# A change to a kernel

A Trainium2 kernel in Tile for eight cores. Each change is traced through the code before it is run; then its result is given, and at the end why.

## The inputs

From the reference program:

~~~python
D_MODEL = 1024
BATCH = 1
SEQ = 4096
DEPTH = 1
HEAD_DIM = 64
MIX_WIDTH = D_MODEL
ATTN_WIDTH = MIX_WIDTH // 2
ATTN_Q_HEADS = ATTN_WIDTH // HEAD_DIM
ATTN_KV_HEADS = 2
KV_WIDTH = ATTN_KV_HEADS * HEAD_DIM
WINDOW = 128
ATTN_BLOCK = 128
RWKV_WIDTH = MIX_WIDTH // 4
RWKV_HEADS = RWKV_WIDTH // HEAD_DIM
DECAY_LORA = 64
ICLR_LORA = 64
RWKV_LN_EPS = 64e-5
GLA_VAL_WIDTH = MIX_WIDTH // 4
GLA_HEADS = 4
GLA_VAL_DIM = GLA_VAL_WIDTH // GLA_HEADS
GLA_KEY_WIDTH = GLA_VAL_WIDTH // 2
GLA_KEY_DIM = GLA_KEY_WIDTH // GLA_HEADS
GLA_GATE_LORA = 16
GLA_GATE_NORMALIZER = 16.0
GLA_CHUNK = 64
IN_SPLITS = (ATTN_WIDTH, KV_WIDTH, KV_WIDTH, ATTN_WIDTH,
             3 * RWKV_WIDTH, RWKV_WIDTH,
             GLA_KEY_WIDTH, GLA_KEY_WIDTH, GLA_VAL_WIDTH, GLA_VAL_WIDTH)
IN_WIDTH = 2 * ATTN_WIDTH + 2 * KV_WIDTH + 4 * RWKV_WIDTH + 2 * GLA_KEY_WIDTH + 2 * GLA_VAL_WIDTH
NORM_EPS = 1e-6
kernel_name = "hybrid_swa_rwkv7_gla_parallel_heads"
~~~

The reference program's inputs, by name, type and shape, before any split over the cores:

~~~text
x: bfloat16 [1, 4096, 1024]
c: bfloat16 [1, 1024]
ada_w: bfloat16 [1, 1024, 3072]
ada_b: bfloat16 [1, 3072]
norm_pre: bfloat16 [1, 1024]
norm_post: bfloat16 [1, 1024]
w_in: bfloat16 [1, 1024, 3072]
w_out: bfloat16 [1, 1024, 1024]
attn_sinks: bfloat16 [1, 8]
rwkv_mu_rkv: bfloat16 [1, 768]
rwkv_mu_w: bfloat16 [1, 1024]
rwkv_mu_a: bfloat16 [1, 1024]
rwkv_w0: bfloat16 [1, 256]
rwkv_w1: bfloat16 [1, 1024, 64]
rwkv_w2: bfloat16 [1, 64, 256]
rwkv_a0: bfloat16 [1, 256]
rwkv_a1: bfloat16 [1, 1024, 64]
rwkv_a2: bfloat16 [1, 64, 256]
rwkv_k_k: bfloat16 [1, 256]
rwkv_k_a: bfloat16 [1, 256]
rwkv_r_k: bfloat16 [1, 4, 64]
rwkv_ln_w: bfloat16 [1, 256]
rwkv_ln_b: bfloat16 [1, 256]
gla_gk1: bfloat16 [1, 1024, 16]
gla_gk2: bfloat16 [1, 16, 128]
gla_gk_b: bfloat16 [1, 128]
gla_norm_w: bfloat16 [1, 64]
~~~

## The kernel

This version passes the check below. Parts that the changes do not touch are left out, as marked.

~~~python
import numpy as np
import ml_dtypes
from concourse import mybir, bass
from concourse.libnrt import (
    PhysicalAddress,
    get_dma_mask_from_physical,
    logical_to_physical_core_id,
)
BF = mybir.dt.bfloat16
F32 = mybir.dt.float32
U16 = mybir.dt.uint16
A = mybir.AluOpType
# ... lines 13 to 19 left out
def _constants():
    t = np.arange(128)
    ident = np.eye(128)
    blk = (t[:, None] // 64 == t[None, :] // 64).astype(np.float64)
    center = ident - blk / 64.0
# ... lines 25 to 28 left out
    strict = (t64 < s64).astype(np.float64)
    ident2 = (t64 == s64).astype(np.float64)
    gram = np.concatenate([strict_t, incl_t] * 4, axis=1)
# ... lines 32 to 34 left out
    parts = dict(
        ident=ident,
        half_ident=0.5 * ident,
        blk=blk,
        half_blk=0.5 * blk,
        mean_blk=blk / 64.0,
        center=center,
        gram=gram,
        strict=strict,
        ident2=ident2,
# ... lines 45 to 51 left out
    return np.concatenate(list(parts.values()), axis=1).astype(NP_BF), offs
# ... lines 53 to 73 left out
def _per_core():
    tab = np.zeros((8, 128, 12), np.float32)
# ... lines 76 to 80 left out
def kernel(tc, ins, outs, dbg=None):
# ... lines 82 to 93 left out
    V, S, P, PE = nc.vector, nc.scalar, nc.gpsimd, nc.tensor
# ... lines 95 to 99 left out
    ):
        S.preload_act_table_set("natural_log_exp_and_others")
        def bank(tag):
            return gr.tile([128, 512], F32, name=tag, tag=tag, bufs=2 if tag[0] == "p" else 1)
        rot = [0]
        def lane():
            rot[0] = (rot[0] + 1) % 4
            return bank(f"l{rot[0]}")
        def after(later, earlier):
            tc.add_manual_dep(later.ins, earlier.ins.name, mybir.DependencyInfo(mybir.DependencyClass.NoSync, mybir.DependencyReason.DATA), reason="table order")
        share = {
            "sga0": "eplus0", "sga1": "eplus1", "sga2": "alpha0", "sga3": "alpha1", "A1G": "rrk",
# ... lines 112 to 114 left out
        def sb(shape, dt, name, pool=ap):
            return pool.tile(shape, dt, name=name, tag=share.get(name, name))
        rows_a = sb([19, 128], BF, "rows_a")
        S.dma_start(out=rows_a[0:8, :], in_=ins["c"][0].rearrange("(r p) -> r p", p=128))
        S.dma_start(out=rows_a[8:16, :], in_=ins["norm_pre"][0].rearrange("(r p) -> r p", p=128))
        S.dma_start(out=rows_a[16:19, :], in_=ins["ada_b"][0].rearrange("(r p) -> r p", p=128))
        cst = sb([128, cst_np.shape[1]], BF, "cst")
        def C(name):
            o, n = offs[name]
            return cst[:, o : o + n]
# ... lines 125 to 127 left out
        for lo, hi in ((1280, 2048), (2304, 2816), (0, 768), (2048, 2304), (2816, 3072), (768, 1280)):
            W[lo, hi] = arena[:, apos : apos + 8 * (hi - lo)].rearrange("p (k n) -> p k n", k=8)
            apos += 8 * (hi - lo)
        def win(k, col, n):
            for (lo, hi), t in W.items():
                if lo <= col and col + n <= hi:
                    return t[:, k, col - lo : col - lo + n]
        xn = arena[:, 24576:29696].rearrange("p (i d) -> p i d", d=1024)
        TK = arena[:, 0:4096].rearrange("p (a i n) -> p a i n", a=2, i=4)
        X = arena[:, 4096:6144].rearrange("p (a i e n) -> p a i e n", a=2, i=4, e=2)
        GS = arena[:, 24576:28672].rearrange("p (a i n) -> p a i n", a=2, i=4)
# ... lines 139 to 144 left out
        xall = sb([128, 8, 450], BF, "xall")
        xall_f = xall[:].rearrange("p r n -> p (r n)")
# ... lines 147 to 153 left out
        tab = sb([128, 12], F32, "tab")
        nc.sync.dma_start(out=tab[:], in_=tab_d[bass.ds(pid, 1), :, :].rearrange("a p n -> (a p) n"))
# ... lines 156 to 160 left out
        def load_rows(t, base, names, eng):
            pos = 0
            for nm, n in names:
                src = ins[nm][0]
                if nm == "rwkv_r_k":
# ... lines 166 to 175 left out
        load_rows(rows_b, 0, (("gla_gk_b", 1), ("rwkv_mu_w", 8), ("rwkv_mu_a", 8), ("rwkv_mu_rkv", 6)), nc.sync)
        w_src = ins["w_in"][0].rearrange("(k p) n -> p k n", p=128)
        def load_w(lo, hi, eng):
            for (a, b), t in W.items():
                if a <= lo and hi <= b:
                    return eng.dma_start(out=t[:, :, lo - a : hi - a], in_=w_src[:, :, lo:hi])
        gk1 = sb([128, 8, 16], BF, "gk1")
        w2a = sb([128, 2, 256], BF, "w2a")
        V.memset(w2a[:], 0.0)
        gk2 = sb([16, 128], BF, "gk2")
        k_aug = sb([69, 2, 640], BF, "k_aug")
# ... lines 187 to 194 stand in the diff
        P.memset(Pst[:, :, 0, :], 0.0)
        Mbd = sb([128, 2, 128], BF, "Mbd")
        P.memset(Mbd[:], 0.0)
        SinBD = sb([128, 2, 128], BF, "SinBD")
        P.memset(SinBD[:], 0.0)
        SgBD = sb([128, 256], BF, "SgBD")
        P.memset(SgBD[:], 0.0)
        ones_c = sb([128, 128], BF, "ones_c")
        V.memset(ones_c[:], 1.0)
        ps = lane()[:].bitcast(BF)
        PE.transpose(ps[:, 0:19], rows_a[:], C("ident")[0:19, 0:19])
# ... lines 206 to 208 left out
        S.activation(ce[:], pva[:, 0:8], AF.Exp, scale=-1.0)
# ... lines 210 to 213 left out
        ps = lane()
# ... lines 215 to 223 left out
        def load(*a_, **k_):
            d = Q.dma_start(*a_, **k_)
            after(d, gate_dma)
        after(load_w(1536, 1792, Q), gate_dma)
# ... lines 228 to 233 left out
        load_rows(
            rows_c, NR1,
            (
                ("rwkv_k_k", 2), ("rwkv_w0", 2), ("rwkv_a0", 2), ("rwkv_k_a", 2), ("rwkv_r_k", 2), ("rwkv_ln_w", 2),
# ... lines 238 to 243 left out
        for lo, hi in ((1280, 1536), (1792, 2048), (2304, 2816), (2048, 2304), (2816, 3072), (768, 1280), (0, 768)):
            after(load_w(lo, hi, Q), gate_dma)
# ... lines 246 to 255 left out
        V.scalar_tensor_tensor(mod[:], ada[:, 8:16], 1.0, pva[:, 8:16], A.add, A.mult)
# ... lines 257 to 260 left out
        hT = sb([128, 8, 640], BF, "hT")
        for lo, hi in ((0, 2), (2, 5)):
            for i in range(lo, hi):
                src = xt[:, i, :] if i < 4 else xh
                if i % 2 == 0:
                    S.activation(xn[:, i, :], src, AF.Square, accum_out=ssx[:, i : i + 1])
                else:
                    after(V.tensor_tensor_reduce(xn[:, i, :], src, src, 1.0, 0.0, A.mult, A.add, ssx[:, i : i + 1]), mine_inst)
            S.activation(rsx[:, lo:hi], ssx[:, lo:hi], AF.Ln, scale=1.0 / 1024, bias=eps6[:])
            S.activation(rsx[:, lo:hi], rsx[:, lo:hi], AF.Exp, scale=-0.5)
            for i in range(lo, hi):
                src = xt[:, i, :] if i < 4 else xh
                V.tensor_scalar_mul(xn[:, i, :], src, rsx[:, i : i + 1])
        for k in range(8):
            ps = (bank(("pA", "pB")[k // 2 % 2]) if k < 4 else bank(f"l{k - 4}"))[:].bitcast(BF)
            for i in range(5):
                o = 0 if i == 4 else 128 + 128 * i
                PE.transpose(ps[:, o : o + 128], xn[:, i, 128 * k : 128 * k + 128], C("ident"))
            if k % 2 == 0:
                V.tensor_scalar(hT[:, k, :], ps[:, 0:640], mod[:, k : k + 1], ada[:, k : k + 1], A.mult, A.add)
            else:
                S.activation(hT[:, k, :], ps[:, 0:640], AF.Identity, scale=mod[:, k : k + 1], bias=ada[:, k : k + 1])
        V.tensor_scalar_mul(hT[:, :, 127:128], hT[:, :, 127:128], tab[:, 0:1])
        ps = lane()[:].bitcast(BF)
        PE.transpose(ps[:, 0:NR1], rows_b[:], C("ident")[0:NR1, 0:NR1])
        pvb = sb([128, NR1 + NR2], F32, "pvb")
        V.tensor_copy(pvb[:, 0:NR1], ps[:, 0:NR1])
        ps = lane()[:].bitcast(BF)
        PE.transpose(ps[:, 0:NR2], rows_c[:], C("ident")[0:NR2, 0:NR2])
        V.tensor_copy(pvb[:, NR1 : NR1 + NR2], ps[:, 0:NR2])
        def par(nm, j=0):
            o, n = rb[nm]
            return pvb[:, o + j : o + j + 1]
        def parn(nm):
            o, n = rb[nm]
            return pvb[:, o : o + n]
        omu = sb([128, 6], F32, "omu")
        V.tensor_scalar(omu[:], parn("rwkv_mu_rkv"), -1.0, 1.0, A.mult, A.add)
        hw0 = sb([128, 4], F32, "hw0")
        V.tensor_scalar_mul(hw0[:, 0:2], parn("rwkv_w0"), 0.5)
# ... lines 301 to 306 stand in the diff
        hln = sb([128, 5], F32, "hln")
        V.tensor_scalar_mul(hln[:, 0:2], parn("rwkv_ln_w"), 0.5)
        V.tensor_scalar_mul(hln[:, 2:4], parn("rwkv_ln_b"), 0.5)
        V.tensor_scalar_mul(hln[:, 4:5], parn("gla_norm_w"), 0.5)
        ngkb = sb([128, 1], F32, "ngkb")
        V.tensor_scalar_mul(ngkb[:], parn("gla_gk_b"), -1.0)
        for u, nm in enumerate(("rwkv_mu_w", "rwkv_mu_a")):
            o, n = rb[nm]
            sl = slice(64 * u, 64 * u + 64)
            P.tensor_tensor(lora_s[:, :, sl], lora1[:, :, sl], pvb[:, o : o + n].unsqueeze(2).to_broadcast([128, 8, 64]), A.mult)
        lora_m = lora1
        P.tensor_tensor(lora_m, lora1, lora_s, A.subtract)
        def project(col, n=128, rhs_lo=128, rhs_n=512):
            ps = bank("pA")
# ... lines 321 to 383 stand in the diff
        for k in range(8):
            PE.matmul(ps[:], lora_s[:, k, :], hT[:, k, 127:639], start=False, stop=k == 7)
# ... lines 386 to 543 stand in the diff
                V.scalar_tensor_tensor(Pst[:, p, ch + 1, :], ps[:, 0:128], Dall[:, p, ch : ch + 1], DBp[:, p, ch, :], A.mult, A.add)
        GT, Yloc = [], []
        xchg = sb([128, 450], BF, "xchg")
        for p in range(2):
# ... lines 548 to 554 stand in the diff
        ps = project(2304)
        gq = sb([128, 512], BF, "gq")
        S.activation(gq[:], ps[:], AF.Copy, scale=float(32.0**-0.5))
        ps_k = project(2432)
        Vg = sb([128, 4, 256], BF, "Vg")
        for i in range(4):
            ps = bank("pB")
            for k in range(8):
                PE.matmul(ps[:, 0:256], hT[:, k, 128 + 128 * i : 256 + 128 * i], win(k, 2560, 256), start=k == 0, stop=k == 7)
            S.copy(Vg[:, i, :], ps[:, 0:256])
        gb = sb([128, 512], F32, "gb")
        V.tensor_scalar_mul(gnz[:], gnz[:], -1.0 / 16.0)
        V.tensor_tensor_scan(gb[:], ones_c[:, 0:1].to_broadcast([128, 512]), gnz[:], 0.0, A.mult, A.add)
        P.memset(Zq, 0.0)
        gb4 = gb[:].rearrange("p (i t) -> p i t", t=128)
        gd = wk.tile([128, 512], F32, name="gd", tag="fB")[:].rearrange("p (i t) -> p i t", t=128)
        V.tensor_tensor(gd, gb4, gb4[:, :, 63:64].to_broadcast([128, 4, 128]), A.subtract)
        V.tensor_scalar(gd, gd, 80.0, -80.0, A.min, A.max)
        gep = wk.tile([128, 512], BF, name="gep", tag="bC")
        gem = wk.tile([128, 512], BF, name="gem", tag="bB")
        gef = sb([128, 512], BF, "gef")
        S.activation(gep[:], gd.rearrange("p i t -> p (i t)"), AF.Exp)
        S.activation(gem[:], gd.rearrange("p i t -> p (i t)"), AF.Exp, scale=-1.0)
        S.activation(gef[:], gb[:], AF.Exp)
# ... lines 579 to 584 left out
        S.activation(gde[:], gdd[:], AF.Exp)
        gkt = sb([128, 512], BF, "gkt")
        V.tensor_mul(gkt[:], ps_k[:], gem[:])
        for h in range(4):
            hs_ = slice(32 * h, 32 * h + 32)
            eng = V if h % 2 == 0 else P
            eng.tensor_mul(Zq[hs_, :, h, :], gq[hs_, :].rearrange("p (i t) -> p i t", t=128), gep[hs_, :].rearrange("p (i t) -> p i t", t=128))
# ... lines 592 to 594 left out
        ps_t = bank("pB")
        for i in range(4):
            tok = slice(128 * i, 128 * i + 128)
            PE.matmul(ps_t[:, tok], gkt[:, tok], C("ident"), start=True, stop=True)
        S.copy(ktok[:].rearrange("p i t -> p (i t)"), ps_t[:])
        for i in range(4):
            tok = slice(128 * i, 128 * i + 128)
            ps = bank("pB")
            PE.matmul(ps[:], gkt[:, tok], Zq[:, i, :, :].rearrange("p h t -> p (h t)"), start=True, stop=True)
            V.tensor_tensor(Gat[:, i, :].rearrange("p (h t) -> p h t", h=4), ps[:].rearrange("p (h t) -> p h t", h=4), C("causal_t").unsqueeze(1).to_broadcast([128, 4, 128]), A.mult)
        Rst = sb([128, 5, 64], BF, "Rst")
        Rf = sb([128, 64], F32, "Rf")
        for i in range(4):
            ps = bank("pB")
# ... lines 609 to 613 left out
            else:
                V.tensor_tensor(Rf[:], ps[:, 0:64], Rf[:], A.add)
# ... lines 616 to 621 left out
        for u in range(2):
            ps = bank("pB")
# ... lines 624 to 631 left out
        with tc.collective(replica_groups=GROUPS, shared_outs=[xall[:]], sems=1) as cc:
            inc = cc.remote_dma_broadcast_einops(xall[:], xchg[:], remote_sem=cc.sems[0], repeat="R p f -> S p R f")
            cc.wait_inc(cc.sems[0], inc, acquire=[xall[:]])
        for p in range(2):
            gp = bank("l2")
            yp = bank("l3")
            for ch in range(8):
                for e in range(2):
                    es = slice(64 * e, 64 * e + 64)
# ... lines 641 to 649 left out
        def gate(col, name):
            ps = project(col)
            th = wk.tile([128, 512], BF, name="gth", tag="bA")
            tanh(th[:], ps[:], scale=0.5)
            o = wk.tile([128, 512], BF, name=name, tag="bC") if name[:3] == "sgr" else sb([128, 512], BF, name)
            V.scalar_tensor_tensor(o[:], th[:], 1.0, ps[:], A.add, A.mult)
# ... lines 656 to 659 left out
        for lo, n in ((0, 128), (128, 512)):
            ps = project(512, 128, lo, n)
            for g in range(2):
                V.tensor_copy(k_aug[0:64, g, lo : lo + n], ps[64 * g : 64 * g + 64, 0:n])
        Va = sb([128, 5, 128], BF, "Va")
        for i in range(5):
            ps = bank("pA")
            for k in range(8):
                PE.matmul(ps[:, 0:128], hT[:, k, 128 * i : 128 * i + 128], win(k, 640, 128), start=k == 0, stop=k == 7)
            V.tensor_copy(Va[:, i, :], ps[:, 0:128])
        def q_proj(g):
            ps = project(128 * g)
            for e in range(2):
                S.activation(q_aug[0:64, 2 * g + e, :], ps[64 * e : 64 * e + 64, :], AF.Copy, scale=0.125)
# ... lines 674 to 679 left out
        V.tensor_copy(sk[0:8, :], C("ident")[0:8, 0:8])
        V.tensor_tensor(sk[0:8, :], sk[0:8, :], pvb[0:8, o : o + 1].to_broadcast([8, 8]), A.mult)
        ps = bank("pA")
        PE.matmul(ps[:, 0:8], ones_c[:], sk[:], start=True, stop=True)
        V.tensor_copy(sinks[:], ps[:, 0:8])
        mixT = hT[:].rearrange("p k t -> p (k t)")[:, 0:4096].rearrange("p (k t) -> p k t", k=8)
        def attend(i, g, ba, bb):
            cur = bank(ba)
            prv = bank(bb)
            for h4 in range(4):
                lq = q_aug[:, 4 * g + h4, 128 * i : 128 * i + 128]
                hs_ = slice(128 * h4, 128 * h4 + 128)
                PE.matmul(prv[:, hs_], lq, k_aug[:, g, 128 * i : 128 * i + 128], start=True, stop=True)
                PE.matmul(cur[:, hs_], lq, k_aug[:, g, 128 * i + 128 : 128 * i + 256], start=True, stop=True)
            V.copy_predicated(cur[:], prevm[:].rearrange("p h t -> p (h t)"), prv[:])
            nm = wk.tile([128, 4], F32, name="nm", tag="nm")
            V.tensor_reduce(nm[:], cur[:].rearrange("p (h t) -> p h t", h=4), AX.X, A.max)
            skg = sinks[:, 4 * g : 4 * g + 4]
            V.tensor_tensor(nm[:], nm[:], skg, A.max)
            es_ = wk.tile([128, 4], F32, name="es", tag="es")
            V.tensor_tensor(es_[:], skg, nm[:], A.subtract)
            V.tensor_scalar_mul(nm[:], nm[:], -1.0)
            S.activation(es_[:], es_[:], AF.Exp)
            rs = wk.tile([128, 4], F32, name="rs", tag="rs")
            Pm = wk.tile([128, 512], BF, name="Pm", tag="bA")[:].rearrange("p (h t) -> p h t", h=4)
            for h4 in range(4):
                hs_ = slice(128 * h4, 128 * h4 + 128)
                S.activation(Pm[:, h4, :], cur[:, hs_], AF.Exp, bias=nm[:, h4 : h4 + 1], accum_out=rs[:, h4 : h4 + 1])
            V.tensor_tensor(rs[:], rs[:], es_[:], A.add)
            V.reciprocal(rs[:], rs[:])
            dg = wk.tile([128, 512], BF, name="dg", tag="bC")[:].rearrange("p (h t) -> p h t", h=4)
            pt = bank(bb)
            for h4 in range(4):
                hs_ = slice(128 * h4, 128 * h4 + 128)
                V.tensor_scalar_mul(dg[:, h4, :], C("half_ident"), rs[:, h4 : h4 + 1])
                PE.matmul(pt[:, hs_], Pm[:, h4, :], dg[:, h4, :], start=True, stop=True)
            PT = wk.tile([128, 4, 128], BF, name="PT", tag="PT")
            S.copy(PT[:].rearrange("p h t -> p (h t)"), pt[:])
            PTc = wk.tile([128, 512], BF, name="PTc", tag="bB")[:].rearrange("p (h t) -> p h t", h=4)
            PTp = PT
            V.tensor_tensor(PTc, PT[:], C("causal_t").unsqueeze(1).to_broadcast([128, 4, 128]), A.mult)
            V.tensor_tensor(PTp[:], PT[:], PTc, A.subtract)
            op = bank(ba)
            for e in range(2):
                o = op[64 * e : 64 * e + 64, 0:256]
                PE.matmul(o, Va[:, i + 1, 64 * g : 64 * g + 64], PTc[:, e::2, :], start=True, stop=False)
                PE.matmul(o, Va[:, i, 64 * g : 64 * g + 64], PTp[:, e::2, :], start=False, stop=True)
            for u in range(2):
                V.tensor_tensor(sga[2 * g + u][:, 128 * i : 128 * i + 128], op[:, 128 * u : 128 * u + 128], sga[2 * g + u][:, 128 * i : 128 * i + 128], A.mult)
# ... lines 729 to 734 stand in the diff
        def tiles(ap_):
            return ap_.rearrange("p (i t) -> p i t", t=128)
        for p in range(2):
            sg = gate(2048 + 128 * p, f"sgr{p}")
            V.scalar_tensor_tensor(A2[:, :, p, :], tiles(bonus[p][:]), hln[:, 2 + p : 3 + p], tiles(sg[:]), A.add, A.mult)
            V.tensor_scalar_mul(A1G[:, :, p, :], tiles(sg[:]), hln[:, p : p + 1])
        for p in range(2):
            sg = gate(2816 + 128 * p, f"sgg{p}")
            V.tensor_scalar_mul(A1G[:, :, 2 + p, :], tiles(sg[:]), hln[:, 4:5])
        gg = sb([128, 8], F32, "gg")
        V.tensor_mul(gg[:], ada[:, 16:24], parn("norm_post"))
        gg_hi = sb([128, 8], BF, "gg_hi")
        gg_lo = sb([128, 8], BF, "gg_lo")
        V.tensor_copy(gg_hi[:], gg[:])
        V.tensor_sub(gg_lo[:], gg[:], gg_hi[:])
        gg_row = sb([128, 1024], BF, "gg_row")
        for hf in range(2):
            ps = bank("pA")
            for k in range(4):
                kk = 4 * hf + k
# ... lines 755 to 788 stand in the diff
        V.memset(epsg[:], 1e-5)
        xr = Z[:].rearrange("p a c z t -> p (a c z t)").rearrange("p (i d) -> p i d", i=4)
        nc.sync.dma_start(out=xr, in_=x[0, bass.ds(pid * 512, 512), :].rearrange("(i p) d -> p i d", p=128))
        ot = xr
        reload = S.preload_act_table_set("natural_log_exp_and_others")
        for t in tanhs:
            after(reload, t)
        def finish(i):
            tok = slice(128 * i, 128 * i + 128)
            yp = bank("pA")
            for u in range(4):
                o = yp[:, 128 * u : 128 * u + 128]
                if u < 2:
                    PE.matmul(o, SinBD[:, u, :], GT[u][:, tok], start=True, stop=False)
                    PE.matmul(o, C("ident"), Yloc[u][:, tok], start=False, stop=True)
                else:
                    PE.matmul(o, SgBD[:, 128 * (u - 2) : 128 * (u - 2) + 128], qg[:, tok], start=True, stop=False)
                    PE.matmul(o, C("ident"), Gloc[:, u - 2, tok], start=False, stop=True)
            ysq = wk.tile([128, 512], BF, name="ysq", tag="bA")
            S.activation(ysq[:], yp[:], AF.Square)
            mp = bank("pA")
            PE.matmul(mp[:], C("mean_blk"), ysq[:], start=True, stop=True)
            lr = wk.tile([128, 512], F32, name="lr", tag="fA")
            l1 = S.activation(lr[:, 0:256], mp[:, 0:256], AF.Ln, bias=epsr[:])
            after(l1, reload)
            S.activation(lr[:, 256:512], mp[:, 256:512], AF.Ln, bias=epsg[:])
            ri = wk.tile([128, 512], BF, name="ri", tag="bB")
            S.activation(ri[:], lr[:], AF.Exp, scale=-0.5)
            V.tensor_mul(ri[:], ri[:], A1G[:, i].rearrange("p u t -> p (u t)"))
            V.tensor_mul(ri[:, 0:256], yp[:, 0:256], ri[:, 0:256])
            V.tensor_mul(mixT[:, 6:8, tok], yp[:, 256:512].rearrange("p (u t) -> p u t", u=2), ri[:, 256:512].rearrange("p (u t) -> p u t", u=2))
            V.tensor_add(mixT[:, 4:6, tok], ri[:, 0:256].rearrange("p (u t) -> p u t", u=2), A2[:, i])
            yps = []
            s2 = wk.tile([128, 2], F32, name="s2", tag="s2")
            for hf in range(2):
                ps = bank("pB")
                for k in range(8):
                    PE.matmul(ps[:], sga[k][:, tok] if k < 4 else mixT[:, k, tok], w_out[:, k, 512 * hf : 512 * hf + 512], start=k == 0, stop=k == 7)
                jk = wk.tile([128, 512], BF, name="jk", tag="bB")
                S.activation(jk[:], ps[:], AF.Square, accum_out=s2[:, hf : hf + 1])
                yps.append(ps)
            s1 = wk.tile([128, 1], F32, name="s1", tag="s1")
            V.tensor_tensor(s1[:], s2[:, 0:1], s2[:, 1:2], A.add)
            S.activation(s1[:], s1[:], AF.Ln, scale=1.0 / 1024, bias=eps6[:])
            S.activation(s1[:], s1[:], AF.Exp, scale=-0.5)
            for hf in range(2):
                fs = slice(512 * hf, 512 * hf + 512)
                o1 = wk.tile([128, 512], BF, name="o1", tag="bC")
                S.activation(o1[:], yps[hf][:], AF.Copy, scale=s1[:])
# ... lines 838 to 842 left out
        attend(3, 1, "l2", "l3")
# ... lines 844 to 866 left out
~~~

## The check

Each version is built for the chip and then run in the instruction-level simulator with its race detector on. The run must end, and the outputs must be finite and agree with the reference within bounds. A version can fail by a data race, a semaphore race, a deadlock, NaN or inf, wrong values, a read of memory that it has not written, or a refusal by the build. The simulator fills memory that was never written with NaN and refuses most reads of bytes that still belong to an earlier tile. Tile gives a tile its slot at its first write; tiles of one tag take their slots in the order in which the code first writes them, while other ready work may be reordered; a deadlock over slots is found when the kernel is built. The race detector takes semaphore waits and drains, with what follows from them, as order. Queue order serves between TensorE's matmuls and transposes, except in the row-tile case below; on another engine it does not order a compute instruction's write after an earlier compute instruction's read, whatever the distance. It also counts as data races, when nothing orders them, two engines on one PSUM bank and 32-partition quadrant, reads included; two matmuls from different row tiles of one tiling mode into one bank and quadrant; and two Pool instructions in which different Q7 cores both read or both write the same 16 partitions, the cores being counted from each operand's start partition. A wait on an engine's compute instruction covers its earlier compute instructions. Most reads of SBUF or PSUM bytes last written under another tensor's name are refused, padding included.

## Change 1, to the kernel above

~~~diff
--- before.py
+++ after.py
@@ -187,8 +187,8 @@
         prevm = sb([128, 4, 128], U16, "prevm")
         Z = sb([128, 2, 8, 4, 64], BF, "Z")
         P.memset(Z[:], 0.0)
-        eprev = sb([128, 2, 8, 64], BF, "eprev")
-        P.memset(eprev[:, :, :, 0:1], 1.0)
+        epl = sb([128, 2, 8, 65], BF, "epl")
+        P.memset(epl[:, :, :, 0:1], 1.0)
         DBp = sb([128, 2, 8, 128], BF, "DBp")
         P.memset(DBp[:], 0.0)
         Pst = sb([128, 2, 9, 128], BF, "Pst")
@@ -301,6 +301,8 @@
         V.tensor_scalar_mul(hw0[:, 2:4], parn("rwkv_a0"), 0.5)
         nkk = sb([128, 2], F32, "nkk")
         V.tensor_scalar_mul(nkk[:], parn("rwkv_k_k"), -1.0)
+        hkk = sb([128, 2], F32, "hkk")
+        V.tensor_scalar_mul(hkk[:], parn("rwkv_k_k"), 0.5)
         hka = sb([128, 4], F32, "hka")
         V.tensor_scalar_mul(hka[:, 0:2], parn("rwkv_k_a"), 0.5)
         V.tensor_scalar(hka[:, 2:4], parn("rwkv_k_a"), -0.5, 1.0, A.mult, A.add)
@@ -321,63 +323,63 @@
             for k in range(8):
                 PE.matmul(ps[0:n, 0:rhs_n], win(k, col, n), hT[:, k, rhs_lo : rhs_lo + rhs_n], start=k == 0, stop=k == 7)
             return ps
+        lastnle = []
+        tanhs = []
+        def tanh(o, i_, **kw):
+            t = S.activation(o, i_, AF.Tanh, **kw)
+            for l_ in lastnle:
+                after(t, l_)
+            tanhs.append(t)
+        def shift_mix(j, o):
+            col = 1280 + 128 * j
+            ps = project(col)
+            hp = bank("pB")
+            for k in range(8):
+                PE.matmul(hp[:, 0:1], win(k, col, 128), hT[:, k, 127:128], start=k == 0, stop=k == 7)
+            t1 = wk.tile([128, 514], BF, name="t1", tag="t1")
+            mu = par("rwkv_mu_rkv", j)
+            S.activation(t1[:, 2:514], ps[:], AF.Copy, scale=mu)
+            S.activation(t1[:, 1:2], hp[:, 0:1], AF.Copy, scale=mu)
+            V.scalar_tensor_tensor(o, ps[:], omu[:, j : j + 1], t1[:, 1:513], A.mult, A.add)
+            return o
+        rrk = sb([128, 4, 512], BF, "rrk")
+        kraw = [shift_mix(2 + p, rrk[:, 2 + p, :]) for p in range(2)]
+        blk2 = sb([128, 2, 128], BF, "blk2")
+        hblk = sb([128, 2, 128], BF, "hblk")
+        kk2 = sb([128, 2], F32, "kk2")
+        V.tensor_mul(kk2[:], parn("rwkv_k_k"), parn("rwkv_k_k"))
+        b15 = sb([128, 2], F32, "b15")
+        V.memset(b15[:, 0:1], 15.0 * float(np.log(2.0)))
+        V.memset(b15[:, 1:2], 2.0**-62)
+        alpha = []
+        for p in range(2):
+            V.tensor_scalar_mul(blk2[:, p, :], C("blk"), kk2[:, p : p + 1])
+            V.tensor_scalar_mul(hblk[:, p, :], C("half_blk"), par("rwkv_r_k", p))
+            sq = wk.tile([128, 512], BF, name="sq", tag="bA")
+            P.tensor_tensor(sq[:], kraw[p], kraw[p], A.mult)
+            ps = bank("pB")
+            PE.matmul(ps[:], blk2[:, p, :], sq[:], start=True, stop=True)
+            ssk = wk.tile([128, 512], F32, name="ssk", tag="fA")
+            S.activation(ssk[:], ps[:], AF.Ln, scale=float(2.0**30), bias=b15[:, 1:2])
+            rn = wk.tile([128, 512], F32, name="rn", tag="fB")
+            lastnle.append(S.activation(rn[:], ssk[:], AF.Exp, scale=-0.5, bias=b15[:, 0:1]))
+            al = sb([128, 512], BF, f"alpha{p}")
+            V.scalar_tensor_tensor(al[:], rn[:], 1e12, kraw[p], A.min, A.mult)
+            alpha.append(al)
         ps = bank("pA")
         for k in range(8):
             PE.matmul(ps[0:16, :], gk1[:, k, :], hT[:, k, 128:640], start=k == 0, stop=k == 7)
         gkm = xall_f[0:16, 3072:3584]
         S.copy(gkm, ps[0:16, :])
-        ps = lane()
+        ps = bank("pB")
         PE.matmul(ps[:], gk2[:], gkm, start=True, stop=True)
         gnz = sb([128, 512], F32, "gnz")
         V.tensor_scalar(gnz[:], ps[:], -1.0, ngkb[:], A.mult, A.add)
         gab = wk.tile([128, 512], F32, name="gab", tag="fA")
         S.activation(gab[:], gnz[:], AF.Abs)
         S.activation(gab[:], gab[:], AF.Exp, scale=-1.0)
-        S.activation(gab[:], gab[:], AF.Ln, bias=1.0)
+        lastnle.append(S.activation(gab[:], gab[:], AF.Ln, bias=1.0))
         V.scalar_tensor_tensor(gnz[:], gnz[:], 0.0, gab[:], A.max, A.add)
-        mixed = {}
-        def shift_mix(j, dt_name):
-            col = 1280 + 128 * j
-            ps = project(col)
-            hp = lane()
-            for k in range(8):
-                PE.matmul(hp[:, 0:1], win(k, col, 128), hT[:, k, 127:128], start=k == 0, stop=k == 7)
-            t1 = wk.tile([128, 514], BF, name="t1", tag="t1")
-            mu = par("rwkv_mu_rkv", j)
-            S.activation(t1[:, 2:514], ps[:], AF.Copy, scale=mu)
-            S.activation(t1[:, 1:2], hp[:, 0:1], AF.Copy, scale=mu)
-            if j < 4:
-                o = rrk[:, j, :]
-            else:
-                o = sb([128, 512], BF, dt_name)[:]
-            V.scalar_tensor_tensor(o, ps[:], omu[:, j : j + 1], t1[:, 1:513], A.mult, A.add)
-            return o
-        rrk = sb([128, 4, 512], BF, "rrk")
-        kraw = [shift_mix(2 + p, f"kraw{p}") for p in range(2)]
-        alpha = []
-        lastnle = None
-        for p in range(2):
-            sq = wk.tile([128, 512], BF, name="sq", tag="bA")
-            S.activation(sq[:], kraw[p], AF.Square, scale=par("rwkv_k_k", p))
-            ps = lane()
-            PE.matmul(ps[:], C("blk"), sq[:], start=True, stop=True)
-            ssk = wk.tile([128, 512], F32, name="ssk", tag="fA")
-            V.tensor_scalar(ssk[:], ps[:], 1e-24, float(2.0**30), A.max, A.mult)
-            S.activation(ssk[:], ssk[:], AF.Ln)
-            b15 = sb([128, 1], F32, "b15")
-            if p == 0:
-                V.memset(b15[:], 15.0 * float(np.log(2.0)))
-                b15_0 = b15
-            rn = wk.tile([128, 512], F32, name="rn", tag="fB")
-            lastnle = S.activation(rn[:], ssk[:], AF.Exp, scale=-0.5, bias=b15_0[:])
-            al = sb([128, 512], BF, f"alpha{p}")
-            V.scalar_tensor_tensor(al[:], kraw[p], nkk[:, p : p + 1], rn[:], A.mult, A.mult)
-            alpha.append(al)
-        tanhs = []
-        def tanh(o, i_, **kw):
-            t = S.activation(o, i_, AF.Tanh, **kw)
-            after(t, lastnle)
-            tanhs.append(t)
         ps = bank("pA")
         for k in range(8):
             PE.matmul(ps[:], lora_m[:, k, :], hT[:, k, 128:640], start=k == 0, stop=False)
@@ -386,158 +388,163 @@
         lmid = sb([128, 512], BF, "lmid")
         S.copy(lmid[64:128, :], ps[64:128, :])
         tanh(lmid[0:64, :], ps[0:64, :])
-        eplus, eminus, tha = [], [], []
         tha2 = sb([128, 2, 512], BF, "tha2")
         Dall = sb([128, 2, 8], F32, "Dall")
-        for p in range(2):
-            ps = lane()
+        hs = -0.5 * float(np.exp(-0.5))
+        rr, vv, rt, at, bt, kt, bonus = [], [], [], [], [], [], []
+        def prepare(p):
+            ps = bank("pB")
             PE.matmul(ps[:], w2a[:, 0, 128 * p : 128 * p + 128], lmid[:], start=True, stop=True)
             lw = wk.tile([128, 512], F32, name="lw", tag="fA")
             tanh(lw[:], ps[:], scale=0.5, bias=hw0[:, p : p + 1])
-            hs = -0.5 * float(np.exp(-0.5))
-            V.tensor_scalar(lw[:], lw[:], hs, hs, A.mult, A.add)
+            P.tensor_scalar(lw[:], lw[:], hs, hs, A.mult, A.add)
             bcum = wk.tile([128, 512], F32, name="bcum", tag="fB")
             V.tensor_tensor_scan(bcum[:], C("reset"), lw[:], 0.0, A.mult, A.add)
-            ep = sb([128, 512], BF, f"eplus{p}")
             em = sb([128, 512], BF, f"eminus{p}")
-            S.activation(ep[:], bcum[:], AF.Exp)
+            b3 = bcum[:].rearrange("p (c t) -> p c t", t=64)
+            S.activation(epl[:, p, :, 1:65], b3, AF.Exp)
             S.activation(em[:], bcum[:], AF.Exp, scale=-1.0)
-            b3 = bcum[:].rearrange("p (c t) -> p c t", t=64)
-            S.activation(eprev[:, p, :, 1:64], b3[:, :, 0:63], AF.Exp)
             S.activation(Dall[:, p, :], b3[:, :, 63], AF.Exp)
-            eplus.append(ep)
-            eminus.append(em)
-            ps = lane()
+            ps = bank("pB")
             PE.matmul(ps[:], w2a[:, 1, 128 * p : 128 * p + 128], lmid[:], start=True, stop=True)
             th = tha2[:, p, :]
             tanh(th, ps[:], scale=0.5, bias=hw0[:, 2 + p : 3 + p])
-            tha.append(th)
-        rr = [shift_mix(0 + p, f"rr{p}") for p in range(2)]
-        vv = [shift_mix(4 + p, f"vv{p}") for p in range(2)]
-        rt, at, bt, kt, bonus = [], [], [], [], []
-        for p in range(2):
+            r0 = shift_mix(0 + p, rrk[:, p, :])
+            v_ = shift_mix(4 + p, sb([128, 512], BF, f"vv{p}")[:])
+            def chunks(ap_):
+                return ap_.rearrange("p (c t) -> p c t", t=64)
+            a_ = sb([128, 512], BF, f"at{p}")
+            V.scalar_tensor_tensor(chunks(a_[:]), chunks(alpha[p][:]), nkk[:, p : p + 1], epl[:, p, :, 0:64], A.mult, A.mult)
             r_ = sb([128, 512], BF, f"rt{p}")
-            V.tensor_mul(r_[:], rr[p], eplus[p][:])
-            a_ = sb([128, 512], BF, f"at{p}")
-            V.tensor_mul(a_[:], alpha[p][:], eprev[:, p, :, :].rearrange("p c t -> p (c t)"))
+            V.tensor_mul(chunks(r_[:]), chunks(r0), epl[:, p, :, 1:65])
             for e in range(2):
                 sl = slice(64 * e, 64 * e + 64)
-                P.tensor_copy(Z[sl, p, :, 2 * e, :], a_[sl, :].rearrange("p (c t) -> p c t", t=64))
-                P.tensor_copy(Z[sl, p, :, 2 * e + 1, :], r_[sl, :].rearrange("p (c t) -> p c t", t=64))
+                P.tensor_copy(Z[sl, p, :, 2 * e, :], chunks(a_[sl, :]))
+                P.tensor_copy(Z[sl, p, :, 2 * e + 1, :], chunks(r_[sl, :]))
             am = wk.tile([128, 512], BF, name="am", tag="bB")
-            V.tensor_scalar(am[:], tha[p], -0.5, -0.5, A.mult, A.add)
+            V.tensor_scalar(am[:], th, hkk[:, p : p + 1], hkk[:, p : p + 1], A.mult, A.add)
             V.tensor_mul(am[:], am[:], alpha[p][:])
             b_ = sb([128, 512], BF, f"bt{p}")
-            V.tensor_mul(b_[:], am[:], eminus[p][:])
+            V.tensor_mul(b_[:], am[:], em[:])
             km = wk.tile([128, 512], BF, name="km", tag="bC")
-            V.tensor_scalar(km[:], tha[p], hka[:, p : p + 1], hka[:, 2 + p : 3 + p], A.mult, A.add)
+            V.tensor_scalar(km[:], th, hka[:, p : p + 1], hka[:, 2 + p : 3 + p], A.mult, A.add)
             V.tensor_mul(km[:], km[:], kraw[p])
             k_ = sb([128, 512], BF, f"kt{p}")
-            V.tensor_mul(k_[:], km[:], eminus[p][:])
+            V.tensor_mul(k_[:], km[:], em[:])
             rkk = wk.tile([128, 512], BF, name="rkk", tag="rkk")
-            V.scalar_tensor_tensor(rkk[:], rr[p], par("rwkv_r_k", p), km[:], A.mult, A.mult)
-            ps = lane()
-            PE.matmul(ps[:], C("half_blk"), rkk[:], start=True, stop=True)
-            bo = sb([128, 512], BF, f"bonus{p}")
-            V.tensor_mul(bo[:], ps[:], vv[p])
+            P.tensor_tensor(rkk[:], r0, km[:], A.mult)
+            rr.append(r0)
+            vv.append(v_)
             rt.append(r_)
             at.append(a_)
             bt.append(b_)
             kt.append(k_)
+            return rkk
+        def add_bonus(p, rkk):
+            ps = bank("pB")
+            PE.matmul(ps[:], hblk[:, p, :], rkk[:], start=True, stop=True)
+            bo = sb([128, 512], BF, f"bonus{p}")
+            V.tensor_mul(bo[:], ps[:], vv[p])
             bonus.append(bo)
         QT = sb([128, 2, 8, 64], BF, "QT")
         MT = sb([128, 2, 8, 64], BF, "MT")
         Yl = sb([128, 2, 8, 64], BF, "Yl")
-        for p in range(2):
-            for i in range(4):
-                tok = slice(128 * i, 128 * i + 128)
-                ps = bank(f"l{i}")
-                PE.matmul(ps[:, 0:128], vv[p][:, tok], C("center"), start=True, stop=True)
-                PE.matmul(ps[:, 128:256], bt[p][:, tok], C("ident"), start=True, stop=True)
-                PE.matmul(ps[:, 256:384], kt[p][:, tok], C("ident"), start=True, stop=True)
-                PE.matmul(ps[:, 384:512], at[p][:, tok], C("ident"), start=True, stop=True)
-                S.copy(TK[:, p, i, :], ps[:])
-                ps = bank(f"l{i}")
-                ps2 = bank(f"l{i}")
-                for c in range(2):
-                    ch = 2 * i + c
-                    tk = slice(128 * i + 64 * c, 128 * i + 64 * c + 64)
-                    sl = slice(64 * c, 64 * c + 64)
-                    zr = Z[:, p, ch, :, :].rearrange("p a t -> p (a t)")
-                    PE.matmul(ps[sl, 0:256], bt[p][:, tk], zr, start=True, stop=True)
-                    PE.matmul(ps[sl, 256:512], kt[p][:, tk], zr, start=True, stop=True)
-                    for e in range(2):
-                        PE.matmul(ps2[sl, 64 * e : 64 * e + 64], Z[:, p, ch, 2 * e, :], bt[p][:, tk], start=True, stop=True)
-                V.tensor_mul(GS[:, p, i, :], ps[:], C("gram"))
-                G4 = GS[:, p, i, :].rearrange("p (m e x t) -> p m e x t", m=2, e=2, x=2)
-                UA = wk.tile([128, 2, 2, 64], BF, name="UA", tag=f"UA{i}")
-                Tt = wk.tile([128, 2, 64], BF, name="Tt", tag=f"Tt{i}")
-                V.tensor_tensor(UA[:, :, 1, :], ps2[:, 0:128].rearrange("p (e t) -> p e t", e=2), C("strict").unsqueeze(1).to_broadcast([128, 2, 64]), A.mult)
-                V.tensor_tensor(Tt[:], G4[:, 0, :, 0, :], C("ident2").unsqueeze(1).to_broadcast([128, 2, 64]), A.add)
+        def chunk_group(p, i):
+            tok = slice(128 * i, 128 * i + 128)
+            ps = bank(f"l{i}")
+            PE.matmul(ps[:, 0:128], vv[p][:, tok], C("center"), start=True, stop=True)
+            PE.matmul(ps[:, 128:256], bt[p][:, tok], C("ident"), start=True, stop=True)
+            PE.matmul(ps[:, 256:384], kt[p][:, tok], C("ident"), start=True, stop=True)
+            PE.matmul(ps[:, 384:512], at[p][:, tok], C("ident"), start=True, stop=True)
+            S.copy(TK[:, p, i, :], ps[:])
+            ps = bank(f"l{i}")
+            ps2 = bank(f"l{i}")
+            for c in range(2):
+                ch = 2 * i + c
+                tk = slice(128 * i + 64 * c, 128 * i + 64 * c + 64)
+                sl = slice(64 * c, 64 * c + 64)
+                zr = Z[:, p, ch, :, :].rearrange("p a t -> p (a t)")
+                PE.matmul(ps[sl, 0:256], bt[p][:, tk], zr, start=True, stop=True)
+                PE.matmul(ps[sl, 256:512], kt[p][:, tk], zr, start=True, stop=True)
+                for e in range(2):
+                    PE.matmul(ps2[sl, 64 * e : 64 * e + 64], Z[:, p, ch, 2 * e, :], bt[p][:, tk], start=True, stop=True)
+            V.tensor_mul(GS[:, p, i, :], ps[:], C("gram"))
+            G4 = GS[:, p, i, :].rearrange("p (m e x t) -> p m e x t", m=2, e=2, x=2)
+            UA = wk.tile([128, 2, 2, 64], BF, name="UA", tag=f"UA{i}")
+            Tt = wk.tile([128, 2, 64], BF, name="Tt", tag=f"Tt{i}")
+            V.tensor_tensor(UA[:, :, 1, :], ps2[:, 0:128].rearrange("p (e t) -> p e t", e=2), C("strict").unsqueeze(1).to_broadcast([128, 2, 64]), A.mult)
+            V.tensor_tensor(Tt[:], G4[:, 0, :, 0, :], C("ident2").unsqueeze(1).to_broadcast([128, 2, 64]), A.add)
+            for c in range(2):
+                sl = slice(64 * c, 64 * c + 64)
+                for e in range(2):
+                    PE.matmul(ps2[sl, 128 + 64 * e : 192 + 64 * e], G4[sl, 1, e, 0, :], TK[sl, p, i, 64 * e : 64 * e + 64], start=True, stop=True)
+            AkV = wk.tile([128, 2, 64], BF, name="AkV", tag=f"AkV{i}", bufs=1)
+            V.tensor_copy(AkV[:], ps2[:, 128:256].rearrange("p (e t) -> p e t", e=2))
+            for st in range(6):
+                np_ = bank(f"l{i}")
                 for c in range(2):
                     sl = slice(64 * c, 64 * c + 64)
                     for e in range(2):
-                        PE.matmul(ps2[sl, 128 + 64 * e : 192 + 64 * e], G4[sl, 1, e, 0, :], TK[sl, p, i, 64 * e : 64 * e + 64], start=True, stop=True)
-                AkV = wk.tile([128, 2, 64], BF, name="AkV", tag=f"AkV{i}", bufs=1)
-                V.tensor_copy(AkV[:], ps2[:, 128:256].rearrange("p (e t) -> p e t", e=2))
-                for st in range(6):
-                    np_ = bank(f"l{i}")
-                    for c in range(2):
-                        sl = slice(64 * c, 64 * c + 64)
-                        for e in range(2):
-                            U_ap = G4[sl, 0, e, 0, :] if st == 0 else UA[sl, e, 0, :]
-                            A_ap = UA[sl, e, 1, :]
-                            o = 192 * e
-                            if st < 4:
-                                PE.matmul(np_[sl, o : o + 64], A_ap, U_ap, start=True, stop=True)
-                            if st < 5:
-                                PE.matmul(np_[sl, o + 64 : o + 128], U_ap, A_ap, start=True, stop=True)
-                            if st > 0:
-                                PE.matmul(np_[sl, o + 128 : o + 192], A_ap, Tt[sl, e, :], start=True, stop=True)
-                    n4 = np_[:, 0:384].rearrange("p (e x t) -> p e x t", e=2, x=3)
-                    if st < 5:
-                        UA2 = wk.tile([128, 2, 2, 64], BF, name="UA", tag=f"UA{i}")
-                        lo = 0 if st < 4 else 1
-                        S.copy(UA2[:, :, lo:2, :], n4[:, :, lo:2, :])
-                    if st > 0:
-                        Tt2 = wk.tile([128, 2, 64], BF, name="Tt", tag=f"Tt{i}")
-                        V.tensor_tensor(Tt2[:], n4[:, :, 2, :], Tt[:], A.add)
-                        Tt = Tt2
-                    if st < 5:
-                        UA = UA2
-                xp = bank(f"l{i}")
-                for c in range(2):
-                    sl = slice(64 * c, 64 * c + 64)
-                    for e in range(2):
-                        PE.matmul(xp[sl, 128 * e : 128 * e + 64], Tt[sl, e, :], TK[sl, p, i, 384 + 64 * e : 448 + 64 * e], start=True, stop=True)
-                        PE.matmul(xp[sl, 128 * e + 64 : 128 * e + 128], Tt[sl, e, :], AkV[sl, e, :], start=True, stop=True)
-                S.copy(X[:, p, i, :, :], xp[:, 0:256].rearrange("p (e t) -> p e t", e=2))
-                for c in range(2):
-                    ch = 2 * i + c
-                    sl = slice(64 * c, 64 * c + 64)
-                    qp = bank(f"l{i}")
-                    for e in range(2):
-                        es = slice(64 * e, 64 * e + 64)
-                        W_ = X[sl, p, i, e, 0:64]
-                        Uv = X[sl, p, i, e, 64:128]
-                        Vt = TK[sl, p, i, 64 * e : 64 * e + 64]
-                        Bt = TK[sl, p, i, 128 + 64 * e : 192 + 64 * e]
-                        Kt = TK[sl, p, i, 256 + 64 * e : 320 + 64 * e]
-                        PE.matmul(qp[es, 0:64], W_, G4[sl, 0, e, 1, :], start=True, stop=True)
-                        PE.matmul(qp[es, 64:128], W_, Bt, start=True, stop=True)
-                        PE.matmul(qp[es, 128:192], Bt, Uv, start=True, stop=False)
-                        PE.matmul(qp[es, 128:192], Kt, Vt, start=False, stop=True)
-                        PE.matmul(qp[es, 192:256], Uv, G4[sl, 0, e, 1, :], start=True, stop=False)
-                        PE.matmul(qp[es, 192:256], Vt, G4[sl, 1, e, 1, :], start=False, stop=True)
-                    V.tensor_tensor(QT[:, p, ch, :], qp[:, 0:64], rt[p][:, 64 * ch : 64 * ch + 64], A.add)
-                    V.tensor_tensor(MT[:, p, ch, :], qp[:, 64:128], C("ident2"), A.add)
-                    V.tensor_scalar_mul(DBp[:, p, ch, 64:128], qp[:, 128:192], Dall[:, p, ch : ch + 1])
-                    S.copy(Yl[:, p, ch, :], qp[:, 192:256])
+                        U_ap = G4[sl, 0, e, 0, :] if st == 0 else UA[sl, e, 0, :]
+                        A_ap = UA[sl, e, 1, :]
+                        o = 192 * e
+                        if st < 4:
+                            PE.matmul(np_[sl, o : o + 64], A_ap, U_ap, start=True, stop=True)
+                        if st < 5:
+                            PE.matmul(np_[sl, o + 64 : o + 128], U_ap, A_ap, start=True, stop=True)
+                        if st > 0:
+                            PE.matmul(np_[sl, o + 128 : o + 192], A_ap, Tt[sl, e, :], start=True, stop=True)
+                n4 = np_[:, 0:384].rearrange("p (e x t) -> p e x t", e=2, x=3)
+                if st < 5:
+                    UA2 = wk.tile([128, 2, 2, 64], BF, name="UA", tag=f"UA{i}")
+                    lo = 0 if st < 4 else 1
+                    S.copy(UA2[:, :, lo:2, :], n4[:, :, lo:2, :])
+                if st > 0:
+                    Tt2 = wk.tile([128, 2, 64], BF, name="Tt", tag=f"Tt{i}")
+                    V.tensor_tensor(Tt2[:], n4[:, :, 2, :], Tt[:], A.add)
+                    Tt = Tt2
+                if st < 5:
+                    UA = UA2
+            xp = bank(f"l{i}")
+            for c in range(2):
+                sl = slice(64 * c, 64 * c + 64)
+                for e in range(2):
+                    PE.matmul(xp[sl, 128 * e : 128 * e + 64], Tt[sl, e, :], TK[sl, p, i, 384 + 64 * e : 448 + 64 * e], start=True, stop=True)
+                    PE.matmul(xp[sl, 128 * e + 64 : 128 * e + 128], Tt[sl, e, :], AkV[sl, e, :], start=True, stop=True)
+            S.copy(X[:, p, i, :, :], xp[:, 0:256].rearrange("p (e t) -> p e t", e=2))
+            for c in range(2):
+                ch = 2 * i + c
+                sl = slice(64 * c, 64 * c + 64)
+                qp = bank(f"l{i}")
+                for e in range(2):
+                    es = slice(64 * e, 64 * e + 64)
+                    W_ = X[sl, p, i, e, 0:64]
+                    Uv = X[sl, p, i, e, 64:128]
+                    Vt = TK[sl, p, i, 64 * e : 64 * e + 64]
+                    Bt = TK[sl, p, i, 128 + 64 * e : 192 + 64 * e]
+                    Kt = TK[sl, p, i, 256 + 64 * e : 320 + 64 * e]
+                    PE.matmul(qp[es, 0:64], W_, G4[sl, 0, e, 1, :], start=True, stop=True)
+                    PE.matmul(qp[es, 64:128], W_, Bt, start=True, stop=True)
+                    PE.matmul(qp[es, 128:192], Bt, Uv, start=True, stop=False)
+                    PE.matmul(qp[es, 128:192], Kt, Vt, start=False, stop=True)
+                    PE.matmul(qp[es, 192:256], Uv, G4[sl, 0, e, 1, :], start=True, stop=False)
+                    PE.matmul(qp[es, 192:256], Vt, G4[sl, 1, e, 1, :], start=False, stop=True)
+                V.tensor_tensor(QT[:, p, ch, :], qp[:, 0:64], rt[p][:, 64 * ch : 64 * ch + 64], A.add)
+                V.tensor_tensor(MT[:, p, ch, :], qp[:, 64:128], C("ident2"), A.add)
+                V.tensor_scalar_mul(DBp[:, p, ch, 64:128], qp[:, 128:192], Dall[:, p, ch : ch + 1])
+                S.copy(Yl[:, p, ch, :], qp[:, 192:256])
+        rkks = []
+        for p in range(2):
+            rkks.append(prepare(p))
+            for i in range(4):
+                chunk_group(p, i)
+        for p in range(2):
+            add_bonus(p, rkks[p])
         for p in range(2):
             V.tensor_copy(Pst[:, p, 0, 0:64], C("ident2"))
         for ch in range(8):
             for p in range(2):
-                ps = bank("pB")
+                ps = lane()
                 for e in range(2):
                     es = slice(64 * e, 64 * e + 64)
                     PE.matmul(ps[es, 0:128], MT[es, p, ch, :], Pst[es, p, ch, :], start=True, stop=True)
@@ -548,7 +555,7 @@
             for e in range(2):
                 es = slice(64 * e, 64 * e + 64)
                 V.tensor_copy(Mbd[es, p, es], Pst[es, p, 8, 0:64])
-            ps = bank("pB")
+            ps = lane()
             PE.matmul(ps[:, 0:128], Mbd[:, p, :], C("ident"), start=True, stop=True)
             V.tensor_copy(xchg[:, 192 * p : 192 * p + 128], ps[:, 0:128])
             V.tensor_copy(xchg[:, 192 * p + 128 : 192 * p + 192], Pst[:, p, 8, 64:128])
@@ -729,6 +736,34 @@
         for i in range(4):
             attend(i, 0, "pB", "pB")
         attend(0, 1, "l0", "l1")
+        Hs = sb([128, 2, 64], BF, "Hs1")
+        Sacc = sb([128, 2, 64], F32, "Sacc")
+        Sg = sb([128, 64], F32, "Sg")
+        Sga = sb([128, 64], F32, "Sga")
+        gDr = sb([128, 8], F32, "gDr")
+        V.tensor_copy(gDr[:], xall[:, :, 448])
+        def Bsl(j):
+            return xall[:, j, 0:384].rearrange("p (q n) -> p q n", q=2)[:, :, 128:192]
+        V.tensor_copy(Hs[:], Bsl(0))
+        V.tensor_scalar_mul(Sacc[:], Hs[:], tab[:, 1:2])
+        V.tensor_copy(Sg[:], xall[:, 0, 384:448])
+        V.tensor_scalar_mul(Sga[:], Sg[:], tab[:, 1:2])
+        for j in range(1, 7):
+            ps = bank("l3")
+            for p in range(2):
+                PE.matmul(ps[:, 64 * p : 64 * p + 64], xall[:, j, 192 * p : 192 * p + 128], Hs[:, p, :], start=True, stop=True)
+            Hn = sb([128, 2, 64], BF, f"Hs{j + 1}")
+            V.tensor_tensor(Hn[:], ps[:, 0:128].rearrange("p (q n) -> p q n", q=2), Bsl(j), A.add)
+            Hs = Hn
+            V.scalar_tensor_tensor(Sacc[:], Hs[:], tab[:, j + 1 : j + 2], Sacc[:], A.mult, A.add)
+            V.scalar_tensor_tensor(Sg[:], Sg[:], gDr[:, j : j + 1], xall[:, j, 384:448], A.mult, A.add)
+            V.scalar_tensor_tensor(Sga[:], Sg[:], tab[:, j + 1 : j + 2], Sga[:], A.mult, A.add)
+        for e in range(2):
+            es = slice(64 * e, 64 * e + 64)
+            V.tensor_copy(SinBD[es, :, es], Sacc[es, :, :])
+        for h in range(4):
+            hs_ = slice(32 * h, 32 * h + 32)
+            V.tensor_copy(SgBD[hs_, 64 * h : 64 * h + 64], Sga[hs_, :])
         attend(1, 1, "l2", "l3")
         A1G = sb([128, 4, 512], BF, "A1G")[:].rearrange("p i (u t) -> p i u t", u=4)
         A2 = sb([128, 2, 512], BF, "A2")[:].rearrange("p a t -> p (a t)").rearrange("p (i u t) -> p i u t", i=4, u=2)
@@ -755,34 +790,6 @@
                 PE.matmul(ps[:, 128 * k : 128 * k + 128], gg_hi[:, kk : kk + 1].to_broadcast([128, 128]), C("ident"), start=True, stop=False)
                 PE.matmul(ps[:, 128 * k : 128 * k + 128], gg_lo[:, kk : kk + 1].to_broadcast([128, 128]), C("ident"), start=False, stop=True)
             S.copy(gg_row[:, 512 * hf : 512 * hf + 512], ps[:])
-        Hs = sb([128, 2, 64], BF, "Hs1")
-        Sacc = sb([128, 2, 64], F32, "Sacc")
-        Sg = sb([128, 64], F32, "Sg")
-        Sga = sb([128, 64], F32, "Sga")
-        gDr = sb([128, 8], F32, "gDr")
-        V.tensor_copy(gDr[:], xall[:, :, 448])
-        def Bsl(j):
-            return xall[:, j, 0:384].rearrange("p (q n) -> p q n", q=2)[:, :, 128:192]
-        V.tensor_copy(Hs[:], Bsl(0))
-        V.tensor_scalar_mul(Sacc[:], Hs[:], tab[:, 1:2])
-        V.tensor_copy(Sg[:], xall[:, 0, 384:448])
-        V.tensor_scalar_mul(Sga[:], Sg[:], tab[:, 1:2])
-        for j in range(1, 7):
-            ps = bank("pA")
-            for p in range(2):
-                PE.matmul(ps[:, 64 * p : 64 * p + 64], xall[:, j, 192 * p : 192 * p + 128], Hs[:, p, :], start=True, stop=True)
-            Hn = sb([128, 2, 64], BF, f"Hs{j + 1}")
-            V.tensor_tensor(Hn[:], ps[:, 0:128].rearrange("p (q n) -> p q n", q=2), Bsl(j), A.add)
-            Hs = Hn
-            V.scalar_tensor_tensor(Sacc[:], Hs[:], tab[:, j + 1 : j + 2], Sacc[:], A.mult, A.add)
-            V.scalar_tensor_tensor(Sg[:], Sg[:], gDr[:, j : j + 1], xall[:, j, 384:448], A.mult, A.add)
-            V.scalar_tensor_tensor(Sga[:], Sg[:], tab[:, j + 1 : j + 2], Sga[:], A.mult, A.add)
-        for e in range(2):
-            es = slice(64 * e, 64 * e + 64)
-            V.tensor_copy(SinBD[es, :, es], Sacc[es, :, :])
-        for h in range(4):
-            hs_ = slice(32 * h, 32 * h + 32)
-            V.tensor_copy(SgBD[hs_, 64 * h : 64 * h + 64], Sga[hs_, :])
         epsr = sb([128, 1], F32, "epsr")
         V.memset(epsr[:], 64e-5)
         epsg = sb([128, 1], F32, "epsg")
~~~

### Trace

1. The hunks in order.
 - `eprev` [128,2,8,64] becomes `epl` [128,2,8,65], and Pool writes column 0 of each chunk.
 - `hkk` [128,2] is new.
 - `shift_mix` and `tanh` move up, and `lastnle` becomes a list. `blk2`, `hblk`, `kk2` and a two-column `b15` are new. The `sq` square moves to Pool, and `hp` and the norm sums go to tag `pB`.
 - The per-head code becomes `prepare(p)`, `add_bonus` and `chunk_group(p, i)`. `eplus` is gone, and Pool gains the `lw` scaling and the `rkk` product.
 - The `Pst` loop and `Mbd` product move from `pB` to `lane()`.
 - The cross-core recursion moves between `attend(0, 1, ...)` and `attend(1, 1, ...)`, from `pA` to `l3`.

2. `epl`: are all bytes written before they are read? Pool's memset writes columns 0:1, and `S.activation(epl[:, p, :, 1:65], b3, AF.Exp)` writes 1..64. `a_` reads 0:64, which is 1, exp(b0)..exp(b62), the old `eprev`. `r_` reads 1:65, which is exp(b0)..exp(b63), the old `eplus`. The values match, and a bf16 start at an odd element is element-aligned.

3. Is the norm still right? Old: `max(ps,1e-24)*2^30`, Ln, then exp(-0.5x + 15 ln2) = 1/sqrt(ps). New: Ln(2^30·ps + 2^-62), whose floor gives rn ≤ 2^46 ≈ 7e13, and `A.min` then caps it at 1e12. That equals the old cap of 1/sqrt(1e-24). `b15` columns 0 and 1 are both memset. `blk2` scales row k of `blk` by kk², and k is the contracted partition, so the sum is Σ kk²·kraw², as before up to rounding.

4. Signs: the old `alpha` carried -k_k and the new one does not. `a_` multiplies by `nkk`. `am` = (0.5·th + 0.5)·k_k, times the new alpha; the old was (-0.5·th - 0.5) times -k_k·…, the same product. `hblk` carries r_k on the contracted partition, so `bonus` keeps its value.

5. Table order: can `tanh` wait on something later? The `lastnle` entries are two `rn` Exps and the `gab` Ln, all created before the first `tanh(lmid...)`. The edges point backwards, so no cycle appears.

6. Slots: in code order both `rkk` tiles live until `add_bonus`, and two slots of tag `rkk` hold them. `wk`'s default count is on an unprinted line, but `V.tensor_tensor(Tt2[:], n4[:, :, 2, :], Tt[:], A.add)` uses two `Tt` tiles of one tag at once without `bufs`, so it is at least 2. That closes it.

7. PSUM: `pA` and `pB` at two each, plus four lanes, make 8 banks. In `chunk_group` `ps` and `ps2` share one-slot `l{i}`. The c=1 matmuls into `ps` and the `GS` product need nothing from `ps2`, so they can go first and free the slot. The `Pst` loop's two matmuls are row tile 0 into partitions 0..63 and row tile 64 into 64..127, in different quadrants. The lane it takes was released by the readers of `qp`.

8. The recursion: `xall` is acquired by `cc.wait_inc` well before. `SinBD` and `SgBD` were zeroed by Pool and are written by Vector as real dependencies. Each `l3` tile is read by the `Hn` add before the next. `attend(1, 1, "l2", "l3")` takes `l3` after the sixth one. Nothing is open here.

9. Space: `epl` adds 32 bytes a partition, `blk2` and `hblk` 512 each, and the small tiles little. About 1.1 KiB is small.

10. Pool neighbours. In code order `prepare(0)` gives Pool `lw` (128 partitions), four `Z` copies, then `rkk` (128 partitions). The e=1 copies start at partition 64, so counted from the operand start core 0 takes partitions 64..79. The full-width instructions start at 0, so core 4 takes 64..79. Does something order each pair?
 - `lw` to the `Z` copies: `lw` feeds `bcum`, `epl`, `a_`, then the copy. That is a chain of waits, closed.
 - `Z` copies to `rkk`: `P.tensor_tensor(rkk[:], r0, km[:], A.mult)` reads `rrk` and `km`, and writes `rkk`. `P.tensor_copy(Z[sl, p, :, 2 * e, :], chunks(a_[sl, :]))` reads `a_` and writes `Z`. They share no tile, so no dependency edge joins them.

11. Could an incidental wait join that pair? `rkk` waits on Vector for the last `km` product. The Vector instructions before it (`a_`, `r_`, `am`, `b_`, the `km` pair) read `alpha`, `epl`, `th`, `em` and `kraw`, none written by those Pool copies. For p=0 no slot of `bB` or `bC` awaits a Pool reader of that kind. So no data dependency carries the completion of the copies to `rkk`, in either order of the two.

12. The Trainium skill's page on the GPSIMD engine says that consecutive Pool instructions are no barrier between the Q7 cores: each core starts its share of the next one when its own is done. Here core 4 reads partitions 64..79 of `r0` and `km` for `rkk`, and core 0 reads 64..79 of `a_` or `r_` for the copy, and likewise both write those partitions. The check counts different cores both reading or both writing the same 16 partitions as a data race, with reads included, so equal bytes are not needed.

13. Did the old printed code have such a pair? Its `Z` copies were followed by copies on the same starts (0 or 64). The full-width `lora_m` lies before them through PE, Scalar and Vector. The later `P.memset(Zq, 0.0)` depends on where `Zq` lies, an unprinted line. The `rkk` product ran on Vector as `V.scalar_tensor_tensor(rkk[:], rr[p], ...)`. So the pair is new.

14. A second place of the same kind: `P.tensor_scalar(lw[:], ...)` of p=1 against the p=0 copies starting at 64. Its waits are on Scalar's tanh. Whether that covers the copies depends on the PE order against `chunk_group(0, i)`, so it is only possible.

15. Weighing: arithmetic, slots, banks and table order hold. What remains is full-width `rkk` on Pool beside copies starting at partition 64, with no data dependency between them. The forecast is a data race between Pool instructions; the doubt is whether the detector needs the two to touch the same tile.

Verdict before the run: it fails with a data race (chance of passing: 27 in 100).

### Result

The version produced NaN or inf.

~~~text
concourse.bass_interp.WorkerFailure: Worker process crashed during simulation: 1 (exit code 1), 2 (exit code 1), 3 (exit code 1), 4 (exit code 1), 5 (exit code 1), 6 (exit code 1), 7 (exit code 1), 8 (exit code 1)
Worker 1 raised bass_rust.NonfiniteError: dt.float32@pA_2801_set:[[512, 128], [1, 512]]_acted has 11489 nonfinite elements, 17.53082275390625%
(The other workers' errors are in this exception's `raised`, and on stderr.)
~~~

## Trying a fix

The message names 11489 nonfinite elements in a pA bank; likely `yp` of `finish`, where one 128-column block is 25%. The `W` loop gives (1280, 2048) the first 6144 arena columns, if `apos` starts at 0 as its 24576 total suggests. `TK` is 0:4096 and `X` 4096:6144. The new loop runs `chunk_group(0, i)` before `prepare(1)`, whose `shift_mix(1, ...)` and `shift_mix(5, ...)` then read `TK` and `X` values as weights. Those hold factors of exp(-bcum), so r and v of pair 1 can explode. Tile orders the accesses but cannot restore the weights. The repair must finish all four projections before the first chunk group; hoisting them keeps the interleaving. Steps 10 and 14 name Pool pairs, changed too: `rkk` on Vector, `lw` in halves.

~~~diff
--- before.py
+++ after.py
@@ -398,5 +398,7 @@
             lw = wk.tile([128, 512], F32, name="lw", tag="fA")
             tanh(lw[:], ps[:], scale=0.5, bias=hw0[:, p : p + 1])
-            P.tensor_scalar(lw[:], lw[:], hs, hs, A.mult, A.add)
+            for e in range(2):
+                sl = slice(64 * e, 64 * e + 64)
+                P.tensor_scalar(lw[sl, :], lw[sl, :], hs, hs, A.mult, A.add)
             bcum = wk.tile([128, 512], F32, name="bcum", tag="fB")
             V.tensor_tensor_scan(bcum[:], C("reset"), lw[:], 0.0, A.mult, A.add)
@@ -410,6 +412,5 @@
             th = tha2[:, p, :]
             tanh(th, ps[:], scale=0.5, bias=hw0[:, 2 + p : 3 + p])
-            r0 = shift_mix(0 + p, rrk[:, p, :])
-            v_ = shift_mix(4 + p, sb([128, 512], BF, f"vv{p}")[:])
+            r0 = rr[p]
             def chunks(ap_):
                 return ap_.rearrange("p (c t) -> p c t", t=64)
@@ -433,7 +434,5 @@
             V.tensor_mul(k_[:], km[:], em[:])
             rkk = wk.tile([128, 512], BF, name="rkk", tag="rkk")
-            P.tensor_tensor(rkk[:], r0, km[:], A.mult)
-            rr.append(r0)
-            vv.append(v_)
+            V.tensor_mul(rkk[:], r0, km[:])
             rt.append(r_)
             at.append(a_)
@@ -534,4 +533,8 @@
                 V.tensor_scalar_mul(DBp[:, p, ch, 64:128], qp[:, 128:192], Dall[:, p, ch : ch + 1])
                 S.copy(Yl[:, p, ch, :], qp[:, 192:256])
+        for p in range(2):
+            rr.append(shift_mix(0 + p, rrk[:, p, :]))
+        for p in range(2):
+            vv.append(shift_mix(4 + p, sb([128, 512], BF, f"vv{p}")[:]))
         rkks = []
         for p in range(2):
~~~

All readers of the 1280 to 2048 weights now come before the first `TK` write, so pair 1 gets true r and v. The `lw` halves start at 0 and 64 like the `Z` copies, which gives each partition the same Pool core, and `rkk` leaves Pool. No tile is added, so space stands. The risks are hidden tag sharing of `vv0` and `vv1`, an unprinted order of `Zq`, and a race in the moved recursion that the NaN hid. Chance of passing: 80 in 100.

The patched version passed the check.

The run confirms that the weights must be read before `TK` and `X` are written. The patch cures that fault; it was not run on a chip. It gives up the projections of pair 1 between the chunk groups and the `rkk` product on Pool. Hoisting pair 0 was not needed: `prepare(0)` already came first. No run tested the `rkk` or `lw` hunk alone, so neither is proven. The start of `apos` was guessed at left-out lines.

## Why change 1 failed

The rule comes from the code: a view that reuses weight bytes may be written only after their last read. Before the change both `rr` and `vv` lists were complete before the chunk loop, and that protected the weights. A chip would be harmed too: the dependencies follow program order, so it reads the same overwritten weights.

The trace in hindsight. No step visited `arena`. Step 1 lists "chunk_group(p, i)" without noting that it writes `TK` and `X`, and the later steps assumed that the weights still stood when `prepare(1)` calls `shift_mix`. The printed definitions of `W`, `TK` and `X`, with the new loop order, show the overwrite if `apos` starts at 0.

The forecast drawn from steps 10 to 13, a data race on the `rkk` pair, was not borne out: the run ended on nonfinite values. The patched version moves `rkk` to Vector and splits `lw`, so its pass does not decide whether the check would have reported step 10's pair or step 14's. Step 15's "arithmetic ... hold" was wrong: it rested on formulas whose inputs were not traced.

To carry over. When a change interleaves stages that were separate loops, list every view carved from a shared arena and check that each weight column is read for the last time before a view over it is first written.
